# A change to a kernel

A Trainium2 kernel in Tile. Each change is traced through the code before it is run; then its result is given, and at the end why.

## The inputs

From the reference program:

~~~python
D_MODEL = 1024
BATCH = 1
SEQ = 1024
DEPTH = 2
RET_HEADS = 4
RET_HEAD_DIM = 128
RET_CHUNK = 128
DSA_HEADS = 8
DSA_HEAD_DIM = 64
DSA_PATTERNS = ((128, 1), (512, 4), (2048, 16))
DSA_BLOCK = 128
T5_BUCKETS = 32
T5_MAX_DIST = 2048
MLSTM_HEADS = 4
MLSTM_HEAD_DIM = 256
MLSTM_CHUNK = 128
MLSTM_CONV = 4
D_FF = 2816
FFN_CONV = 3
LN_EPS = 1e-5
DEEPNORM_ALPHA = (2.0 * DEPTH) ** 0.25
DEEPNORM_BETA = (8.0 * DEPTH) ** -0.25
N_EVEN = (DEPTH + 1) // 2
N_ODD = DEPTH // 2
RET_W = RET_HEADS * RET_HEAD_DIM
DSA_W = DSA_HEADS * DSA_HEAD_DIM
MIX_W_EVEN = RET_W + DSA_W
EVEN_IN = 4 * RET_W + 3 * DSA_W
EVEN_SPLITS = (RET_W, 2 * RET_W, 3 * RET_W, 4 * RET_W, 4 * RET_W + DSA_W, 4 * RET_W + 2 * DSA_W)
MLSTM_W = MLSTM_HEADS * MLSTM_HEAD_DIM
ODD_IN = 4 * MLSTM_W + 2 * MLSTM_HEADS
ODD_SPLITS = (2 * MLSTM_W, 3 * MLSTM_W, 4 * MLSTM_W)
kernel_name = "hybrid_retention_dilated_mlstm_deepnorm"
_drawn_inputs = setup_inputs
def setup_inputs(seed: int = 0) -> dict:
    key = jax.random.key(seed)
    ks = jax.random.split(key, 16)
    f32 = jnp.float32
    def nrm(k, shape, scale):
        return jax.random.normal(k, shape, f32) * scale
    d_in = D_MODEL ** -0.5
    x = nrm(ks[0], (BATCH, SEQ, D_MODEL), 1.0)
    even_scale = np.ones(EVEN_IN, np.float32)
    even_scale[2 * RET_W:3 * RET_W] = DEEPNORM_BETA
    even_scale[4 * RET_W + 2 * DSA_W:] = DEEPNORM_BETA
    even_w_in = nrm(ks[1], (N_EVEN, D_MODEL, EVEN_IN), d_in) * jnp.asarray(even_scale)
    even_w_out = nrm(ks[2], (N_EVEN, MIX_W_EVEN, D_MODEL), MIX_W_EVEN ** -0.5 * DEEPNORM_BETA)
    rel_bias = nrm(ks[3], (T5_BUCKETS, DSA_HEADS), 0.5)
    odd_scale = np.ones(ODD_IN, np.float32)
    odd_scale[2 * MLSTM_W:3 * MLSTM_W] = DEEPNORM_BETA
    odd_w_in = nrm(ks[4], (N_ODD, D_MODEL, ODD_IN), d_in) * jnp.asarray(odd_scale)
    i_bias = nrm(ks[5], (N_ODD, MLSTM_HEADS), 0.1)
    f_bias = jnp.linspace(3.0, 6.0, MLSTM_HEADS, dtype=f32) + nrm(ks[6], (N_ODD, MLSTM_HEADS), 0.1)
    odd_gate_b = jnp.concatenate([i_bias, f_bias], axis=-1)
    odd_conv_w = nrm(ks[7], (N_ODD, MLSTM_CONV, 2 * MLSTM_W), MLSTM_CONV ** -0.5)
    odd_w_out = nrm(ks[8], (N_ODD, MLSTM_W, D_MODEL), MLSTM_W ** -0.5 * DEEPNORM_BETA)
    ffn_w_up = nrm(ks[9], (DEPTH, D_MODEL, 2 * D_FF), d_in * DEEPNORM_BETA)
    ffn_conv_w = nrm(ks[10], (DEPTH, FFN_CONV, D_FF), FFN_CONV ** -0.5)
    ffn_conv_b = nrm(ks[11], (DEPTH, D_FF), 0.02)
    ffn_w_down = nrm(ks[12], (DEPTH, D_FF, D_MODEL), D_FF ** -0.5 * DEEPNORM_BETA)
    ln_g = 1.0 + nrm(ks[13], (DEPTH, 2, D_MODEL), 0.02)
    ln_b = nrm(ks[14], (DEPTH, 2, D_MODEL), 0.02)
    return {"x": x, "even_w_in": even_w_in, "even_w_out": even_w_out, "rel_bias": rel_bias, "odd_w_in": odd_w_in, "odd_gate_b": odd_gate_b, "odd_conv_w": odd_conv_w, "odd_w_out": odd_w_out, "ffn_w_up": ffn_w_up, "ffn_conv_w": ffn_conv_w, "ffn_conv_b": ffn_conv_b, "ffn_w_down": ffn_w_down, "ln_g": ln_g, "ln_b": ln_b}
def setup_inputs(seed=0):
    import zlib
    import numpy as np
    out = dict(_drawn_inputs(seed))
    spreads = {}
    factors = {'rel_bias': 7.818, 'odd_conv_w': 42.984, 'ffn_conv_b': 8.0, 'odd_w_out': 2.743}
    for name, (base, spread) in spreads.items():
        noise = np.random.default_rng([zlib.crc32(name.encode()), seed]).standard_normal(out[name].shape)
        drawn = base * np.exp(spread * noise) if base else spread * noise
        out[name] = __import__('jax').numpy.asarray(drawn.astype(out[name].dtype))
    for name, factor in factors.items():
        out[name] = (out[name] * factor).astype(out[name].dtype)
    return out
~~~

## The kernel

This version passes the check below. Parts that the changes do not touch are left out, as marked.

~~~python
import math
from contextlib import ExitStack, contextmanager
import numpy as np
import concourse.bass as bass
import concourse.tile as tile
from concourse import mybir
from concourse.masks import make_identity
F32 = mybir.dt.float32
F32R = mybir.dt.float32r
AF = mybir.ActivationFunctionType
ALU = mybir.AluOpType
PSUM = bass.MemoryType.PSUM
DRAM = bass.MemoryType.DRAM
P = 128
S = 1024
D = 1024
NT = S // P
KT = D // P
HALF = 512
DEPTH = 2
RET_HEADS = 4
DSA_HEADS = 8
ML_HEADS = 4
ML_DIM = 256
# ... lines 25 to 29 left out
VLEN = S + P - 1
GROUP = 3
LAG = 2
def shape_tables():
# ... lines 34 to 38 left out
    ctab = np.concatenate([cos, cos], 0)
    stab = np.concatenate([-sin, sin], 0)
# ... lines 41 to 46 left out
    qw = np.exp(lg[:, None] * (idx + 1)[None, :]).astype(f32)
    qw = np.broadcast_to(qw.reshape(1, -1), (P, RET_HEADS * P))
# ... lines 49 to 54 left out
    ret = np.concatenate([ctab, stab, dec, qw, kw], 1).astype(f32)
# ... lines 56 to 64 left out
    onehot[bucket, np.arange(VLEN)] = (times > 0).astype(f32)
    nlog = np.where(times > 0, -np.log(np.maximum(times, 1)), BIG).astype(f32)
    nlog = np.broadcast_to(nlog, (DSA_HEADS, VLEN))
    return {
# ... lines 69 to 74 stand in the diff
        pool = lambda name, **kw: ctx.enter_context(tc.tile_pool(name=name, **kw))
        self.const = pool("const", bufs=1)
        self.opp = pool("opp", bufs=1)
# ... lines 78 to 84 stand in the diff
        make_identity(nc, self.ident)
        self.half = self.const.tile([P, 1], F32, name="half")
        nc.gpsimd.memset(self.half, -0.5)
# ... lines 88 to 98 stand in the diff
    def split(self, raw, shape, tag, pool=None):
        nc, pool = self.nc, pool or self.wp
        hi = pool.tile(shape, F32R, name=f"{tag}h", tag=f"{tag}h")
        lo = pool.tile(shape, F32R, name=f"{tag}l", tag=f"{tag}l")
        nc.scalar.copy(out=hi, in_=raw)
        nc.vector.tensor_sub(out=lo, in0=raw, in1=hi)
        return hi, lo
    def split_slab(self, raw):
        return [self.split(raw[:, 4 * b:4 * b + 4, :], [P, 4, P], "w") for b in range(2)]
    def cols(self, w, c0):
        raw = self.rawp.tile([P, KT, P], F32, name="raw", tag="raw")
        self.nc.sync.dma_start(out=raw, in_=w[:, c0:c0 + P].rearrange("(k p) c -> p k c", p=P))
        return self.split_slab(raw)
    def project(self, slab, name="pj"):
        nc = self.nc
        ps = self.pj.tile([P, S], F32, name=name, tag="pj")
        for h in range(2):
            c = slice(h * HALF, (h + 1) * HALF)
# ... lines 117 to 122 stand in the diff
        for k in range(4):
            nc.tensor.matmul(ps, lhsT=ah[:, k, :], rhs=bh[:, k, :], start=start and k == 0, stop=False)
            nc.tensor.matmul(ps, lhsT=ah[:, k, :], rhs=bl[:, k, :], start=False, stop=False)
            nc.tensor.matmul(ps, lhsT=al[:, k, :], rhs=bh[:, k, :], start=False, stop=stop and k == 3)
    def to_operand(self, xt, t):
        nc = self.nc
        c = slice(t * P, (t + 1) * P)
        for g in range(2):
            ps = self.pst("xT")
            for j in range(4):
                k = 4 * g + j
                nc.tensor.transpose(out=ps[:, j * P:(j + 1) * P], in_=xt[:, k * P:(k + 1) * P], identity=self.ident)
            v = ps.rearrange("p (j c) -> p j c", c=P)
            nc.scalar.copy(out=self.op_hi[:, 4 * g:4 * g + 4, c], in_=v)
# ... lines 137 to 143 stand in the diff
        nc.tensor.transpose(out=ps[:, 0:n], in_=rows[0:n, :], identity=self.ident[0:n, 0:n])
        out = self.const.tile([P, n], F32, name=name)
        nc.vector.tensor_copy(out=out, in_=ps[:, 0:n])
        return out
    def rstd(self, var, n):
        nc = self.nc
        ve = self.small.tile([P, n], F32, name="ve", tag=f"ve{n}")
        nc.vector.tensor_scalar_add(out=ve, in0=var, scalar1=EPS)
        r = self.small.tile([P, n], F32, name="rs", tag=f"rs{n}")
        nc.gpsimd.tensor_tensor(out=r, in0=ve, in1=self.half.to_broadcast([P, n]), op=ALU.pow)
        return r
    def norm_tile(self, x, gb):
        nc = self.nc
        st = self.small.tile([P, 12], F32, name="st", tag="st")
        for h in range(2):
            nc.vector.bn_stats(out=st[:, 6 * h:6 * h + 6], in_=x[:, h * HALF:(h + 1) * HALF])
        mv = self.small.tile([P, 2], F32, name="mv", tag="mv")
# ... lines 161 to 164 left out
    def load_gb(self, pool, tag, g, b):
        out = []
        for ap in (g, b):
            t = pool.tile([P, D], F32, name="gb", tag=tag)
# ... lines 169 to 181 stand in the diff
            for dh in range(2):
                dc = slice(dh * HALF, (dh + 1) * HALF)
                w = []
                for kk in range(KT // 2):
                    raw = self.rawp.tile([P, 2, HALF], F32, name="raw", tag="raw")
                    nc.sync.dma_start(out=raw, in_=w_out[2 * kk * P:(2 * kk + 2) * P, dc].rearrange("(k p) c -> p k c", p=P))
                    w.append(self.split(raw, [P, 2, HALF], "d", dp))
                for t in range(NT):
                    tt = slice(t * P, (t + 1) * P)
                    if dh == 0:
# ... lines 192 to 203 stand in the diff
                        nc.sync.dma_start(out=x_after[tt, :], in_=xs[t])
                        if t >= LAG:
                            self.to_operand(xs[t - LAG], t - LAG)
            for t in range(NT - LAG, NT):
                self.to_operand(xs[t], t)
    def combine(self, cp, tp):
        nc = self.nc
        q = lambda kh, th: tuple(o[:, 4 * kh:4 * kh + 4, th * HALF:(th + 1) * HALF] for o in (self.op_hi, self.op_lo))
        b11, b21, b12, b22 = q(0, 0), q(1, 0), q(0, 1), q(1, 1)
# ... lines 213 to 221 stand in the diff
            v1, v, e = tmp("v1"), tmp("v"), tmp("e")
            eng.tensor_sub(out=v1, in0=at(b12, 0), in1=at(b11, 0))
            eng.tensor_sub(out=e, in0=at(b12, 1), in1=at(b11, 1))
            eng.tensor_add(out=v1, in0=v1, in1=e)
            put(t1, v1)
            eng.tensor_sub(out=v, in0=at(b22, 0), in1=v1)
            eng.tensor_add(out=v, in0=v, in1=at(b22, 1))
            put(t2, v)
            v3, e = tmp("v3"), tmp("e")
            eng.tensor_sub(out=v3, in0=at(b22, 0), in1=at(b12, 0))
            eng.tensor_sub(out=e, in0=at(b22, 1), in1=at(b12, 1))
            eng.tensor_add(out=v3, in0=v3, in1=e)
            put(t3, v3)
            eng.tensor_sub(out=v, in0=at(b21, 0), in1=v)
            eng.tensor_add(out=v, in0=v, in1=at(b21, 1))
            put(b12, v)
        return b11, b21, b22, t1, t2, t3, b12
    def pair_raw(self, w, c0):
        raws = []
        for b in range(2):
            raw = self.rawp.tile([P, 4, 2 * P], F32, name="raw", tag="raw")
            self.nc.sync.dma_start(out=raw, in_=w[4 * b * P:4 * (b + 1) * P, c0:c0 + 2 * P].rearrange("(k p) c -> p k c", p=P))
            raws.append(raw)
        return [[raws[b][:, :, a * P:(a + 1) * P] for b in range(2)] for a in range(2)]
# ... lines 246 to 258 stand in the diff
        b11, b21, b22, t1, t2, t3, nt4 = B
        A = self.pair_raw(w, c0)
        part = lambda v: self.split(v, [P, 4, P], "w")
        tmp = lambda n: tp.tile([P, 4, P], F32, name=n, tag="s")
        first, second = slice(0, HALF), slice(HALF, S)
        s1, s2, s3 = tmp("s1"), tmp("s2"), tmp("s3")
        nc.gpsimd.tensor_add(out=s1, in0=A[1][0], in1=A[1][1])
        nc.gpsimd.tensor_sub(out=s2, in0=s1, in1=A[0][0])
        nc.gpsimd.tensor_sub(out=s3, in0=A[0][0], in1=A[1][0])
        c1, u2, u3, u4 = (tp.tile([P, HALF], F32, name=n, tag="c") for n in ("c1", "u2", "u3", "u4"))
        def times(x, y):
            ps = self.pst("up")
            self.product(ps, part(x), y, True, True)
            return ps
        nc.scalar.copy(out=c1, in_=times(A[0][0], b11))
# ... lines 274 to 276 left out
        ps = times(s1, t1)
# ... lines 278 to 283 left out
    def ffn(self, layer, x_dram, w_up, conv_w, conv_b, w_down, gb_of, out):
        nc, tc = self.nc, self.tc
        par = self.row_table(
# ... lines 287 to 290 left out
        tile4 = lambda n: self.xp.tile([P, S], F32, name=n, tag="xs")
        with tc.tile_pool(name="comb", bufs=1) as cp, tc.tile_pool(name="tmp", bufs=3) as tp:
            B = None
            def pair(c0, out):
# ... lines 295 to 317 left out
        with tc.tile_pool(name="act", bufs=6) as ap, tc.tile_pool(name="gb", bufs=2) as gp:
# ... lines 319 to 321 left out
            xs = []
            for t in range(NT):
                xs.append(tile4("xs"))
                nc.sync.dma_start(out=xs[t], in_=x_dram[t * P:(t + 1) * P, :])
            for n in sizes:
# ... lines 327 to 330 left out
                    raw = self.rawp.tile([P, S], F32, name="raw", tag="raw")
                    nc.sync.dma_start(out=raw, in_=act[f])
                    acts.append(self.split(raw, [P, S], "a", ap))
                    raw = self.rawp.tile([P, D], F32, name="raw", tag="raw")
# ... lines 335 to 337 left out
                for t in range(NT):
                    tt = slice(t * P, (t + 1) * P)
                    for dh in range(2):
# ... lines 341 to 347 left out
                        if fs[0] == 0:
                            nc.vector.scalar_tensor_tensor(out=xs[t][:, dc], in0=xs[t][:, dc], scalar=ALPHA, in1=ps, op0=ALU.mult, op1=ALU.add)
                        else:
                            nc.vector.tensor_add(out=xs[t][:, dc], in0=xs[t][:, dc], in1=ps)
                    if last:
                        self.norm_tile(xs[t], gb)
                        nc.sync.dma_start(out=out[tt, :], in_=xs[t])
                        if layer + 1 < DEPTH and t >= LAG:
                            self.to_operand(xs[t - LAG], t - LAG)
                if last and layer + 1 < DEPTH:
                    for t in range(NT - LAG, NT):
                        self.to_operand(xs[t], t)
    def even_mixer(self, w_in, rel_bias, t_onehot, t_nlog, t_ret):
# ... lines 361 to 368 stand in the diff
                nc.scalar.dma_start(out=rb, in_=rel_bias)
                nc.scalar.dma_start(out=oh, in_=t_onehot)
                nc.scalar.dma_start(out=nl, in_=t_nlog)
                for c0 in range(0, VLEN, HALF):
                    n = min(HALF, VLEN - c0)
                    ps = self.pst("bias")
# ... lines 375 to 413 stand in the diff
            row = bass.AP(vd.tensor, vd.offset + (2 * pair + hh) * VLEN, [[1, P], [1, S]])
            nc.sync.dma_start(out=bt, in_=row)
            bias.append(bt)
        heads = (slice(0, 64), slice(64, P))
        probs, pts = {}, {}
        def logits(i):
            n = P * (i + 1)
            ps = [self.pj.tile([P, S], F32, name="s", tag="pj") for _ in heads]
            for c0 in range(0, n, HALF):
                m = min(HALF, n - c0)
                for hh, hp in enumerate(heads):
                    nc.tensor.matmul(ps[hh][:, c0:c0 + m], lhsT=qT[hp, i * P:(i + 1) * P], rhs=kT[hp, c0:c0 + m], start=True, stop=True)
            for hh in range(2):
                p = dp.tile([P, S], F32, name="p", tag="p", bufs=3)
                mn = self.small.tile([P, 1], F32, name="mn", tag="mn")
                nc.vector.tensor_tensor_reduce(
                    out=p[:, 0:n], in0=ps[hh][:, 0:n], in1=bias[hh][:, S - n:], op0=ALU.add, op1=ALU.min,
                    scale=1.0, scalar=3.0e38, accum_out=mn)
                den = self.small.tile([P, 1], F32, name="den", tag="den")
                nc.scalar.activation(out=p[:, 0:n], in_=p[:, 0:n], func=AF.Exp, scale=-1.0, bias=mn, accum_out=den)
                rd = self.small.tile([P, 1], F32, name="rd", tag="rd")
                nc.vector.reciprocal(out=rd, in_=den)
                nc.gpsimd.tensor_scalar_mul(out=p[:, 0:n], in0=p[:, 0:n], scalar1=rd)
                probs[i, hh] = p
# ... lines 438 to 451 stand in the diff
            ps = pts["o"][:, (i % 4) * P:(i % 4 + 1) * P]
            for j in range(i + 1):
                for hh, hp in enumerate(heads):
                    nc.tensor.matmul(ps[hp, :], lhsT=v[:, j, hp], rhs=pts[i, hh][:, j, :], start=j == 0, stop=j == i)
            if i % 4 == 3:
                nc.scalar.copy(out=c3(y[:, (i - 3) * P:(i + 1) * P]), in_=c3(pts["o"])[:, :, ::-1])
# ... lines 458 to 502 stand in the diff
                n = 4 * b + j
                nc.tensor.transpose(out=ps[:, j * P:(j + 1) * P], in_=kT[:, n * P:(n + 1) * P], identity=self.ident)
            nc.scalar.activation(out=kt, in_=c3(ps), func=AF.Copy, scale=kw)
            ps = self.pst("sr")
            for j in range(4):
                c = slice((4 * b + j) * P, (4 * b + j + 1) * P)
                nc.tensor.matmul(ps[:, j * P:(j + 1) * P], lhsT=kT[:, c], rhs=qT[:, c], start=True, stop=True)
            sT = rp.tile([P, 4, P], F32, name="sT", tag="sT", bufs=2)
            nc.vector.tensor_mul(out=sT, in0=c3(ps), in1=dec.unsqueeze(1).to_broadcast([P, 4, P]))
            kv = self.pst("kv")
# ... lines 513 to 518 stand in the diff
                c = slice(n * P, (n + 1) * P)
# ... lines 520 to 526 stand in the diff
                        nc.vector.tensor_copy(out=r, in_=kv[:, jc])
# ... lines 528 to 533 stand in the diff
                nc.vector.bn_stats(out=st[:, j, :], in_=yp[:, j * P:(j + 1) * P])
                nc.vector.bn_aggr(out=mv[:, j, :], in_=st[:, j, :])
            rs = self.rstd(mv[:, :, 1], 4)
            yn = rp.tile([P, 4, P], F32, name="yn", tag="yn", bufs=2)
            for j in range(4):
                nc.vector.tensor_scalar(out=yn[:, j, :], in0=yp[:, j * P:(j + 1) * P], scalar1=mv[:, j, 0:1], scalar2=rs[:, j:j + 1], op0=ALU.subtract, op1=ALU.mult)
# ... lines 540 to 548 stand in the diff
        tab = gp.tile([P, (1 + H) * P], F32, name="otab")
        nc.sync.dma_start(out=tab, in_=t_odd)
        raw = self.rawp.tile([P, KT, P], F32, name="raw", tag="raw")
        nc.gpsimd.memset(raw, 0.0)
        for r0, c0 in ((0, g0), (32, g0 + H)):
            nc.sync.dma_start(out=raw[:, :, r0:r0 + H], in_=w_in[:, c0:c0 + H].rearrange("(k p) c -> p k c", p=P))
        gbias = gp.tile([P, 1], F32, name="gbias")
        nc.sync.dma_start(out=gbias[0:H, :], in_=gate_b[0:H].unsqueeze(1))
# ... lines 557 to 563 stand in the diff
        nc.vector.tensor_scalar(out=f[mid], in0=ps[mid], scalar1=gbias[mid], scalar2=0.0, op0=ALU.add, op1=ALU.min)
# ... lines 565 to 571 stand in the diff
        nc.vector.tensor_tensor_scan(out=a[lo], data0=m[lo], data1=f[lo], initial=0.0, op0=ALU.mult, op1=ALU.add)
        G = row("G")
        nc.gpsimd.memset(G, 0.0)
        nc.vector.tensor_sub(out=G[lo], in0=li[lo], in1=a[lo])
        nc.vector.memset(m[lo], 0.0)
        nc.vector.tensor_copy(out=c3(m[lo])[:, 1:NT, 0:1], in_=c3(a[lo])[:, 0:NT - 1, P - 1:P])
        mx = gp.tile([P, S], F32, name="mx")
        nc.vector.tensor_tensor_scan(out=mx[lo], data0=m[lo], data1=G[lo], initial=0.0, op0=ALU.add, op1=ALU.max)
        mp = gp.tile([H, NT], F32, name="mp")
        nc.vector.memset(mp, 0.0)
        nc.vector.tensor_add(out=mp[:, 1:NT], in0=c3(mx[lo])[:, 0:NT - 1, P - 1], in1=c3(a[lo])[:, 0:NT - 1, P - 1])
        t = row("t")
# ... lines 584 to 593 left out
        gt = gp.tile([P, NT, 4, H], F32, name="gt")
        for t0 in range(0, NT, 4):
# ... lines 596 to 599 left out
        aold = gp.tile([P, H, NT], F32, name="aold")
        ps = self.pst("aold")
        for h in range(H):
            nc.tensor.matmul(ps[:, h * NT:(h + 1) * NT], lhsT=tab[0:H, (1 + h) * P:(2 + h) * P], rhs=last, start=True, stop=True)
        nc.vector.tensor_copy(out=aold, in_=ps[:, 0:H * NT].rearrange("p (h n) -> p h n", h=H))
        nc.vector.tensor_scalar_mul(out=mx[lo], in0=mx[lo], scalar1=-1.0)
        return tab, mx, gt, aold
    def conv_silu(self, ps, out, par, f, n, taps):
        nc = self.nc
        col = lambda k: par[:, k * n + f:k * n + f + 1]
# ... lines 610 to 612 left out
        nc.scalar.activation(out=out, in_=out, func=AF.Silu)
    def odd_mixer(self, w_in, gate_b, conv_w, t_odd):
        nc, tc = self.nc, self.tc
# ... lines 616 to 631 stand in the diff
                ps = self.project(self.cols(w_in, f * P), "qk")
# ... lines 633 to 653 stand in the diff
            ps = self.pst("mxb")
            nc.tensor.matmul(ps, lhsT=tab[0:H, (1 + h) * P:(2 + h) * P], rhs=mx[0:H, bc], start=True, stop=True)
            E = gp.tile([P, 4, P], F32, name="E", tag="E", bufs=1)
            nc.vector.tensor_tensor(out=E, in0=c3(ps), in1=tab[:, 0:P].unsqueeze(1).to_broadcast([P, 4, P]), op=ALU.add)
            for j in range(4):
                nc.scalar.activation(out=E[:, j, :], in_=E[:, j, :], func=AF.Exp, bias=gt[:, 4 * b + j, 0, h:h + 1])
            ps = self.pst("sm_")
            for j in range(4):
                c = slice((4 * b + j) * P, (4 * b + j + 1) * P)
                for d in range(2):
# ... lines 664 to 669 stand in the diff
                num = gp.tile([P, ML_DIM + 1], F32, name="num", tag="num", bufs=2)
                if n > 0:
                    pi = self.pst("inter")
                    for d in range(2):
                        nc.tensor.matmul(pi[:, 0:ML_DIM + 1], lhsT=qT[d][:, c], rhs=state[:, d, :], start=d == 0, stop=d == 1)
                    nc.scalar.activation(out=num, in_=pi[:, 0:ML_DIM + 1], func=AF.Copy, scale=gt[:, n, 1, h:h + 1])
                pn = self.pst("intra")
                nc.tensor.matmul(pn[:, 0:ML_DIM + 1], lhsT=E[:, j, :], rhs=v[:, n, :], start=True, stop=True)
                if n > 0:
                    nc.vector.tensor_add(out=num, in0=num, in1=pn[:, 0:ML_DIM + 1])
                else:
                    nc.vector.tensor_copy(out=num, in_=pn[:, 0:ML_DIM + 1])
# ... lines 682 to 688 left out
                if n < NT - 1:
                    ps = self.pst("ktm")
                    for d in range(2):
                        nc.tensor.transpose(out=ps[:, d * P:(d + 1) * P], in_=kT[d][:, c], identity=self.ident)
                    kt = gp.tile([P, ML_DIM], F32, name="ktm", tag="ktm", bufs=2)
                    nc.scalar.activation(out=kt, in_=ps[:, 0:ML_DIM], func=AF.Copy, scale=gt[:, n, 2, h:h + 1])
                    new = gp.tile([P, 2, ML_DIM + 1], F32, name="state", tag="state", bufs=2)
                    for d in range(2):
                        kv = self.pst("kvm")
                        nc.tensor.matmul(kv[:, 0:ML_DIM + 1], lhsT=kt[:, d * P:(d + 1) * P], rhs=v[:, n, :], start=True, stop=True)
                        if n == 0:
                            nc.vector.tensor_copy(out=new[:, d, :], in_=kv[:, 0:ML_DIM + 1])
# ... lines 701 to 712 stand in the diff
        m = Trunk(tc, ctx, cd)
        x0 = a["x"][0]
        out = a["out"][0]
        x1, x2 = (m.dram.tile([S, D], F32, name=n) for n in ("x1", "x2"))
# ... lines 717 to 735 stand in the diff
def kernel(**inputs):
    import concourse.bacc as bacc
    from concourse.bass_utils import run_bass_kernel_spmd
# ... lines 739 to 741 left out
    for name, arr in [(n, inputs[n]) for n in _INS] + list(tables.items()):
# ... lines 743 to 750 left out
~~~

## The check

Each version is built for the chip and then run in the instruction-level simulator with its race detector on. The run must end, and the outputs must be finite and agree with the reference within bounds. A version can fail by a data race, a semaphore race, a deadlock, NaN or inf, wrong values, a read of memory that it has not written, or a refusal by the build. The simulator fills memory that was never written with NaN and refuses most reads of bytes that still belong to an earlier tile. Tile gives a tile its slot at its first write; tiles of one tag take their slots in the order in which the code first writes them, while other ready work may be reordered; a deadlock over slots is found when the kernel is built.

## Change 1, to the kernel above

~~~diff
--- before.py
+++ after.py
@@ -69,6 +69,16 @@
         "t_ret": np.ascontiguousarray(ret), "t_odd": np.ascontiguousarray(odd),
         "t_onehot": onehot, "t_nlog": np.ascontiguousarray(nlog),
     }, cd
+def c3(a):
+    return a.rearrange("p (n c) -> p n c", c=P)
+def drain(steps):
+    for _ in steps:
+        pass
+def interleave(steps, other, most=S):
+    for i, _ in enumerate(steps):
+        if i < most:
+            next(other, None)
+    drain(other)
 class Trunk:
     def __init__(self, tc, ctx, cd):
         self.tc, self.nc, self.ctx, self.cd = tc, tc.nc, ctx, cd
@@ -78,7 +88,7 @@
         self.rawp = pool("rawp", bufs=4)
         self.wp = pool("wp", bufs=7)
         self.xp = pool("xp", bufs=8)
-        self.small = pool("small", bufs=6)
+        self.small = pool("small", bufs=4)
         self.dram = pool("dram", bufs=1, space=DRAM)
         nc = self.nc
         self.ident = self.const.tile([P, P], F32, name="ident")
@@ -88,11 +98,10 @@
         self.op_hi = self.opp.tile([P, KT, S], F32R, name="op_hi")
         self.op_lo = self.opp.tile([P, KT, S], F32R, name="op_lo")
     @contextmanager
-    def psum(self, wide, narrow):
+    def psum(self, **pools):
         with ExitStack() as ctx:
-            if wide:
-                self.pj = ctx.enter_context(self.tc.tile_pool(name="pj", bufs=wide, space=PSUM))
-            self.sm = ctx.enter_context(self.tc.tile_pool(name="sm", bufs=narrow, space=PSUM))
+            for name, bufs in pools.items():
+                setattr(self, name, ctx.enter_context(self.tc.tile_pool(name=name, bufs=bufs, space=PSUM)))
             yield
     def pst(self, name="sm"):
         return self.sm.tile([P, HALF], F32, name=name, tag="sm")
@@ -117,6 +126,12 @@
             for b in range(2):
                 self.product(ps[:, c], slab[b], (self.op_hi[:, 4 * b:4 * b + 4, c], self.op_lo[:, 4 * b:4 * b + 4, c]), b == 0, b == 1)
         return ps
+    def project_half(self, slab, h, name="pr"):
+        ps = self.pr.tile([P, HALF], F32, name=name, tag="pr")
+        c = slice(h * HALF, (h + 1) * HALF)
+        for b in range(2):
+            self.product(ps, slab[b], (self.op_hi[:, 4 * b:4 * b + 4, c], self.op_lo[:, 4 * b:4 * b + 4, c]), b == 0, b == 1)
+        return ps
     def product(self, ps, a, b, start, stop):
         nc = self.nc
         (ah, al), (bh, bl) = a, b
@@ -137,7 +152,7 @@
             nc.vector.tensor_sub(out=self.op_lo[:, 4 * g:4 * g + 4, c], in0=v, in1=self.op_hi[:, 4 * g:4 * g + 4, c])
     def row_table(self, src, n, name):
         nc = self.nc
-        rows = self.const.tile([P, P], F32, name=f"{name}_rows")
+        rows = self.const.tile([P, P], F32, name="rows", tag="rows")
         for r0, ap in src:
             nc.sync.dma_start(out=rows[r0:r0 + ap.shape[0], :], in_=ap)
         ps = self.pst("rows")
@@ -169,13 +184,13 @@
             self.nc.sync.dma_start(out=t, in_=ap.partition_broadcast(P))
             out.append(t)
         return out
-    def mixer_out(self, y, w_out, x_dram, gb_of, x_after):
+    def mixer_out(self, y, w_out, x_dram, gb_of, x_after, order):
         nc, tc = self.nc, self.tc
         with tc.tile_pool(name="outw", bufs=4) as dp, tc.tile_pool(name="outg", bufs=2) as gp:
             gb = self.load_gb(gp, "gb", *gb_of)
             for h in range(2):
                 c = slice(h * HALF, (h + 1) * HALF)
-                for k in range(KT):
+                for k in order:
                     nc.scalar.copy(out=self.op_hi[:, k, c], in_=y[k][:, c])
                     nc.vector.tensor_sub(out=self.op_lo[:, k, c], in0=y[k][:, c], in1=self.op_hi[:, k, c])
             xs = [None] * NT
@@ -192,12 +207,12 @@
                         xs[t] = self.xp.tile([P, D], F32, name="xs", tag="xs")
                         nc.sync.dma_start(out=xs[t], in_=x_dram[tt, :])
                     ps = self.pst("mix")
-                    for k in range(KT):
+                    for i, k in enumerate(order):
                         hi, lo = w[k // 2]
                         hi, lo = hi[:, k % 2, :], lo[:, k % 2, :]
-                        nc.tensor.matmul(ps, lhsT=self.op_hi[:, k, tt], rhs=hi, start=k == 0, stop=False)
+                        nc.tensor.matmul(ps, lhsT=self.op_hi[:, k, tt], rhs=hi, start=i == 0, stop=False)
                         nc.tensor.matmul(ps, lhsT=self.op_hi[:, k, tt], rhs=lo, start=False, stop=False)
-                        nc.tensor.matmul(ps, lhsT=self.op_lo[:, k, tt], rhs=hi, start=False, stop=k == KT - 1)
+                        nc.tensor.matmul(ps, lhsT=self.op_lo[:, k, tt], rhs=hi, start=False, stop=i == KT - 1)
                     nc.vector.scalar_tensor_tensor(out=xs[t][:, dc], in0=xs[t][:, dc], scalar=ALPHA, in1=ps, op0=ALU.mult, op1=ALU.add)
                     if dh == 1:
                         self.norm_tile(xs[t], gb)
@@ -213,9 +228,9 @@
         new = lambda n: tuple(cp.tile([P, 4, HALF], F32R, name=f"{n}{i}") for i in "hl")
         t1, t2, t3 = new("t1"), new("t2"), new("t3")
         for k in range(4):
-            eng = nc.vector if k % 2 else nc.gpsimd
+            eng, tag = (nc.gpsimd, "c") if k == 0 else (nc.vector, "s")
             at = lambda o, i: o[i][:, k, :]
-            tmp = lambda n: tp.tile([P, HALF], F32, name=n, tag="s")
+            tmp = lambda n: tp.tile([P, HALF], F32, name=n, tag=tag)
             def put(dst, v):
                 nc.scalar.copy(out=at(dst, 0), in_=v)
                 eng.tensor_sub(out=at(dst, 1), in0=v, in1=at(dst, 0))
@@ -246,13 +261,13 @@
     def pair_direct(self, w, c0, out):
         nc = self.nc
         A = self.pair_raw(w, c0)
-        for a in range(2):
-            slab = [self.split(A[a][b], [P, 4, P], "w") for b in range(2)]
-            for th in range(2):
-                c = slice(th * HALF, (th + 1) * HALF)
+        slabs = [[self.split(A[a][b], [P, 4, P], "w") for b in range(2)] for a in range(2)]
+        for th in range(2):
+            c = slice(th * HALF, (th + 1) * HALF)
+            for a in range(2):
                 ps = self.pst("up")
                 for b in range(2):
-                    self.product(ps, slab[b], (self.op_hi[:, 4 * b:4 * b + 4, c], self.op_lo[:, 4 * b:4 * b + 4, c]), b == 0, b == 1)
+                    self.product(ps, slabs[a][b], (self.op_hi[:, 4 * b:4 * b + 4, c], self.op_lo[:, 4 * b:4 * b + 4, c]), b == 0, b == 1)
                 nc.scalar.copy(out=out[a][:, c], in_=ps)
     def pair_seven(self, w, c0, out, B, tp):
         nc = self.nc
@@ -361,8 +376,8 @@
         nc, tc = self.nc, self.tc
         y = [None] * KT
         vd = self.dram.tile([DSA_HEADS, VLEN], F32, name="vd")
-        with tc.tile_pool(name="u", bufs=7) as up:
-            with tc.tile_pool(name="bias0", bufs=1) as bp:
+        with tc.tile_pool(name="u", bufs=7) as up, tc.tile_pool(name="uh", bufs=2) as uh:
+            with tc.tile_pool(name="bias0", bufs=1) as bp, self.psum(sm=2):
                 rb = bp.tile([32, DSA_HEADS], F32, name="rb")
                 oh = bp.tile([32, VLEN], F32, name="oh")
                 nl = bp.tile([DSA_HEADS, VLEN], F32, name="nl")
@@ -375,39 +390,53 @@
                     nc.tensor.matmul(ps[0:DSA_HEADS, 0:n], lhsT=rb, rhs=oh[:, c0:c0 + n], start=True, stop=True)
                     nc.vector.scalar_tensor_tensor(out=nl[:, c0:c0 + n], in0=ps[0:DSA_HEADS, 0:n], scalar=-1.0, in1=nl[:, c0:c0 + n], op0=ALU.mult, op1=ALU.add)
                 nc.scalar.dma_start(out=vd, in_=nl)
-            with tc.tile_pool(name="dsa", bufs=1) as dp:
-                for pair in range(DSA_HEADS // 2):
-                    y[4 + pair] = self.dsa_pair(pair, w_in, up, dp, vd)
-            with tc.tile_pool(name="ret", bufs=1) as rp:
+            pairs, rets = DSA_HEADS // 2, RET_HEADS
+            have = {}
+            with tc.tile_pool(name="dsa", bufs=1) as dp, self.psum(pj=2, pr=1, sm=3):
+                drain(self.dsa_inputs(0, w_in, up, uh, have))
+                for pair in range(pairs):
+                    nxt = self.dsa_inputs(pair + 1, w_in, up, uh, have) if pair + 1 < pairs else iter(())
+                    y[4 + pair] = self.xp.tile([P, S], F32, name="yd", tag="xs")
+                    interleave(self.dsa_core(pair, have[pair], y[4 + pair], dp, vd), nxt)
+            with tc.tile_pool(name="ret", bufs=1) as rp, self.psum(pr=3, sm=5):
                 tab = rp.tile([P, 2 * S + 2 * RET_HEADS * P + RET_HEADS], F32, name="rtab")
                 nc.sync.dma_start(out=tab, in_=t_ret)
-                for h in range(RET_HEADS):
-                    y[h] = self.ret_head(h, w_in, up, rp, tab)
+                drain(self.ret_inputs(0, w_in, up, uh, tab, have))
+                for h in range(rets):
+                    nxt = self.ret_inputs(h + 1, w_in, up, uh, tab, have) if h + 1 < rets else iter(())
+                    y[h] = have["r", h]["g"]
+                    interleave(self.ret_core(h, have["r", h], y[h], rp, tab), nxt)
         return y
-    def to_tokens(self, src, dst_of):
-        nc = self.nc
-        for t0 in range(0, NT, 4):
-            ps = self.pst("tok")
-            for j in range(4):
-                nc.tensor.transpose(out=ps[:, j * P:(j + 1) * P], in_=src[:, (t0 + j) * P:(t0 + j + 1) * P], identity=self.ident)
-            nc.vector.tensor_copy(out=dst_of(t0), in_=ps.rearrange("p (j c) -> p j c", c=P))
-    def dsa_pair(self, pair, w_in, up, dp, vd):
+    def to_tokens(self, src, dst):
+        nc = self.nc
+        ps = self.pst("tok")
+        for j in range(4):
+            nc.tensor.transpose(out=ps[:, j * P:(j + 1) * P], in_=src[:, j * P:(j + 1) * P], identity=self.ident)
+        nc.vector.tensor_copy(out=dst, in_=ps.rearrange("p (j c) -> p j c", c=P))
+    def dsa_inputs(self, pair, w_in, up, uh, have):
         nc = self.nc
         base = 4 * RET_HEADS * P
         w = DSA_HEADS * 64
-        ps = self.project(self.cols(w_in, base + pair * P), "qd")
-        qT = up.tile([P, S], F32, name="qT", tag="u")
-        c3 = lambda a: a.rearrange("p (n c) -> p n c", c=P)
-        nc.scalar.mul(out=c3(qT), in_=c3(ps)[:, :, ::-1], mul=-0.125)
-        ps = self.project(self.cols(w_in, base + w + pair * P), "kd")
-        kT = up.tile([P, S], F32, name="kT", tag="u")
-        nc.vector.tensor_copy(out=kT, in_=ps)
-        ps = self.project(self.cols(w_in, base + 2 * w + pair * P), "vd")
-        vT = up.tile([P, S], F32, name="vT", tag="u")
-        nc.scalar.copy(out=vT, in_=ps)
-        v = up.tile([P, NT, P], F32, name="v", tag="u")
-        self.to_tokens(vT, lambda t0: v[:, t0:t0 + 4, :])
-        y = self.xp.tile([P, S], F32, name="yd", tag="xs")
+        tile4 = lambda n: up.tile([P, S], F32, name=n, tag="u")
+        have[pair] = {}
+        for i, n in enumerate("qkv"):
+            slab = self.cols(w_in, base + i * w + pair * P)
+            dst = have[pair][n] = tile4(n)
+            for h in range(2):
+                c = slice(h * HALF, (h + 1) * HALF)
+                ps = self.project_half(slab, h)
+                if n == "q":
+                    nc.scalar.mul(out=c3(dst[:, c]), in_=c3(ps)[:, :, ::-1], mul=-0.125)
+                elif n == "k":
+                    nc.vector.tensor_copy(out=dst[:, c], in_=ps)
+                else:
+                    vT = uh.tile([P, HALF], F32, name="vT", tag="uh")
+                    nc.scalar.copy(out=vT, in_=ps)
+                    self.to_tokens(vT, c3(dst[:, c]))
+                yield
+    def dsa_core(self, pair, src, y, dp, vd):
+        nc = self.nc
+        qT, kT, v = src["q"], src["k"], c3(src["v"])
         bias = []
         for hh in range(2):
             bt = dp.tile([P, S], F32, name="bias", tag="bias", bufs=2)
@@ -438,14 +467,14 @@
         def transposed(i):
             for hh in range(2):
                 p = probs[i, hh]
-                pt = pts[i, hh] = dp.tile([P, NT, P], F32, name="pt", tag="pt", bufs=3)
+                pt = pts[i, hh] = dp.tile([P, NT, P], F32, name="pt", tag="pt", bufs=2)
                 for j0 in range(0, i + 1, 4):
                     nj = min(4, i + 1 - j0)
                     ps = self.pst("pT")
                     for j in range(j0, j0 + nj):
                         nc.tensor.transpose(out=ps[:, (j - j0) * P:(j - j0 + 1) * P], in_=p[:, j * P:(j + 1) * P], identity=self.ident)
                     eng = nc.scalar.copy if (hh + j0 // 4) % 2 else nc.vector.tensor_copy
-                    eng(out=pt[:, j0:j0 + nj, :], in_=ps[:, 0:nj * P].rearrange("p (j c) -> p j c", c=P))
+                    eng(out=pt[:, j0:j0 + nj, :], in_=c3(ps[:, 0:nj * P]))
         def values(i):
             if i % 4 == 0:
                 pts["o"] = self.pst("o")
@@ -458,45 +487,48 @@
         for i in range(NT + 2):
             if i < NT:
                 logits(i)
+            if i >= 2:
+                values(i - 2)
             if 1 <= i <= NT:
                 transposed(i - 1)
-            if i >= 2:
-                values(i - 2)
-        return y
-    def ret_head(self, h, w_in, up, rp, tab):
+            yield
+    def ret_inputs(self, h, w_in, up, uh, tab, have):
         nc = self.nc
         w = RET_HEADS * P
-        ctab, stab = tab[:, 0:S], tab[:, S:2 * S]
+        tile4 = lambda n: up.tile([P, S], F32, name=n, tag="u")
+        got = have["r", h] = {}
+        for n, c0 in (("k", w), ("v", 2 * w), ("q", 0), ("g", 3 * w)):
+            slab = self.cols(w_in, c0 + h * P)
+            dst = got[n] = self.xp.tile([P, S], F32, name="yr", tag="xs") if n == "g" else tile4(n)
+            for half in range(2):
+                c = slice(half * HALF, (half + 1) * HALF)
+                ps = self.project_half(slab, half)
+                if n in "kq":
+                    sw = uh.tile([P, HALF], F32, name="sw", tag="uh")
+                    nc.vector.tensor_mul(out=dst[:, c], in0=ps, in1=tab[:, c])
+                    nc.scalar.copy(out=sw[0:64, :], in_=ps[64:P, :])
+                    nc.scalar.copy(out=sw[64:P, :], in_=ps[0:64, :])
+                    nc.vector.tensor_mul(out=sw, in0=sw, in1=tab[:, S + half * HALF:S + (half + 1) * HALF])
+                    nc.vector.tensor_add(out=dst[:, c], in0=dst[:, c], in1=sw)
+                elif n == "v":
+                    vT = uh.tile([P, HALF], F32, name="vT", tag="uh")
+                    nc.scalar.copy(out=vT, in_=ps)
+                    self.to_tokens(vT, c3(dst[:, c]))
+                else:
+                    nc.scalar.activation(out=dst[:, c], in_=ps, func=AF.Silu)
+                yield
+    def ret_core(self, h, src, y, rp, tab):
+        nc = self.nc
+        w = RET_HEADS * P
         dec = tab[:, 2 * S + h * P:2 * S + (h + 1) * P]
         qw = tab[:, 2 * S + w + h * P:2 * S + w + (h + 1) * P]
         kw = tab[:, 2 * S + 2 * w + h:2 * S + 2 * w + h + 1]
-        def rotated(c0, name):
-            ps = self.project(self.cols(w_in, c0 + h * P), name)
-            out = up.tile([P, S], F32, name=f"{name}T", tag="u")
-            sw = up.tile([P, S], F32, name="sw", tag="u")
-            nc.vector.tensor_mul(out=out, in0=ps, in1=ctab)
-            nc.scalar.copy(out=sw[0:64, :], in_=ps[64:P, :])
-            nc.scalar.copy(out=sw[64:P, :], in_=ps[0:64, :])
-            nc.vector.tensor_mul(out=sw, in0=sw, in1=stab)
-            nc.vector.tensor_add(out=out, in0=out, in1=sw)
-            return out
-        kT = rotated(w, "k")
-        ps = self.project(self.cols(w_in, 2 * w + h * P), "vr")
-        vT = up.tile([P, S], F32, name="vT", tag="u")
-        nc.scalar.copy(out=vT, in_=ps)
-        v = up.tile([P, NT, P], F32, name="v", tag="u")
-        self.to_tokens(vT, lambda t0: v[:, t0:t0 + 4, :])
-        qT = rotated(0, "q")
-        qTw = up.tile([P, S], F32, name="qTw", tag="u")
-        c3 = lambda a: a.rearrange("p (n c) -> p n c", c=P)
-        nc.vector.tensor_mul(out=c3(qTw), in0=c3(qT), in1=qw.unsqueeze(1).to_broadcast([P, NT, P]))
-        ps = self.project(self.cols(w_in, 3 * w + h * P), "g")
-        gate = up.tile([P, S], F32, name="gate", tag="u")
-        nc.scalar.activation(out=gate, in_=ps, func=AF.Silu)
-        y = self.xp.tile([P, S], F32, name="yr", tag="xs")
+        qT, kT, v = src["q"], src["k"], c3(src["v"])
         r_prev = None
         for b in range(2):
             bc = slice(b * HALF, (b + 1) * HALF)
+            qTw = rp.tile([P, HALF], F32, name="qTw", tag="qTw", bufs=2)
+            nc.gpsimd.tensor_mul(out=c3(qTw), in0=c3(qT[:, bc]), in1=qw.unsqueeze(1).to_broadcast([P, 4, P]))
             kt = rp.tile([P, 4, P], F32, name="kt", tag="kt", bufs=2)
             ps = self.pst("kt")
             for j in range(4):
@@ -513,6 +545,7 @@
             for j in range(4):
                 if 4 * b + j < NT - 1:
                     nc.tensor.matmul(kv[:, j * P:(j + 1) * P], lhsT=kt[:, j, :], rhs=v[:, 4 * b + j, :], start=True, stop=True)
+            yield
             yp = self.pst("yr")
             for j in range(4):
                 n = 4 * b + j
@@ -520,7 +553,7 @@
                 jc = slice(j * P, (j + 1) * P)
                 nc.tensor.matmul(yp[:, jc], lhsT=sT[:, j, :], rhs=v[:, n, :], start=True, stop=n == 0)
                 if n > 0:
-                    nc.tensor.matmul(yp[:, jc], lhsT=qTw[:, c], rhs=r_prev, start=False, stop=True)
+                    nc.tensor.matmul(yp[:, jc], lhsT=qTw[:, jc], rhs=r_prev, start=False, stop=True)
                 if n < NT - 1:
                     r = rp.tile([P, P], F32, name="r", tag="r", bufs=3)
                     if n == 0:
@@ -528,6 +561,7 @@
                     else:
                         nc.vector.scalar_tensor_tensor(out=r, in0=r_prev, scalar=self.cd[h], in1=kv[:, jc], op0=ALU.mult, op1=ALU.add)
                     r_prev = r
+                yield
             st = self.small.tile([P, 4, 6], F32, name="str", tag="str")
             mv = self.small.tile([P, 4, 2], F32, name="mvr", tag="mvr")
             for j in range(4):
@@ -540,9 +574,9 @@
             ps = self.pst("yT")
             for j in range(4):
                 nc.tensor.transpose(out=ps[:, j * P:(j + 1) * P], in_=yn[:, j, :], identity=self.ident)
-            nc.vector.tensor_mul(out=y[:, bc], in0=ps, in1=gate[:, bc])
-        return y
-    def odd_gates(self, w_in, gate_b, t_odd, up, gp):
+            nc.vector.tensor_mul(out=y[:, bc], in0=ps, in1=y[:, bc])
+            yield
+    def odd_gates(self, w_in, gate_b, t_odd, gp):
         nc = self.nc
         H = ML_HEADS
         g0 = 4 * ML_HEADS * ML_DIM
@@ -557,7 +591,7 @@
         nc.sync.dma_start(out=gbias[32:32 + H, :], in_=gate_b[H:2 * H].unsqueeze(1))
         ps = self.project(self.split_slab(raw), "gates")
         lo, mid = slice(0, H), slice(32, 32 + H)
-        row = lambda n: up.tile([P, S], F32, name=n, tag="u")
+        row = lambda n: self.xp.tile([P, S], F32, name=n, tag="xs")
         li, f, e = row("li"), row("f"), row("e")
         nc.vector.tensor_scalar_add(out=li[lo], in0=ps[lo], scalar1=gbias[lo])
         nc.scalar.activation(out=e[mid], in_=ps[mid], func=AF.Abs, bias=gbias[mid])
@@ -565,7 +599,6 @@
         nc.scalar.activation(out=e[mid], in_=e[mid], func=AF.Exp, scale=-1.0)
         nc.scalar.activation(out=e[mid], in_=e[mid], func=AF.Ln, bias=1.0)
         nc.vector.tensor_sub(out=f[lo], in0=f[mid], in1=e[mid])
-        c3 = lambda a: a.rearrange("p (n c) -> p n c", c=P)
         m, a = row("m"), row("a")
         nc.vector.memset(m[lo], 1.0)
         nc.vector.memset(c3(m[lo])[:, :, 0:1], 0.0)
@@ -616,16 +649,18 @@
         y = []
         par = self.row_table([(0, conv_w.rearrange("k (f p) -> (k f) p", p=P))], 64, "oddconv")
         with tc.tile_pool(name="ou", bufs=8) as up, tc.tile_pool(name="og", bufs=1) as gp:
-            gates = self.odd_gates(w_in, gate_b, t_odd, up, gp)
+            gates = self.odd_gates(w_in, gate_b, t_odd, gp)
+            have = {}
+            inputs = lambda h: self.ml_inputs(h, w_in, par, up, gp, have) if h < ML_HEADS else iter(())
+            drain(inputs(0))
             for h in range(ML_HEADS):
-                y += self.ml_head(h, w_in, par, gates, up, gp)
+                y += have[h][3]
+                interleave(self.ml_core(h, have[h], gates, gp), inputs(h + 1), 6)
         return y
-    def ml_head(self, h, w_in, par, gates, up, gp):
-        nc = self.nc
-        tab, mx, gt, aold = gates
-        H, W = ML_HEADS, ML_HEADS * ML_DIM
-        c3 = lambda a: a.rearrange("p (n c) -> p n c", c=P)
-        qk = []
+    def ml_inputs(self, h, w_in, par, up, gp, have):
+        nc = self.nc
+        W = ML_HEADS * ML_DIM
+        qk, og = [], []
         for part in range(2):
             for d in range(2):
                 f = part * 8 + 2 * h + d
@@ -633,21 +668,28 @@
                 t = up.tile([P, S], F32, name="qk", tag="u")
                 self.conv_silu(ps, t, par, f, 16, 4)
                 qk.append(t)
-        qT, kT = qk[0:2], qk[2:4]
+                yield
+        for d in range(2):
+            ps = self.project(self.cols(w_in, 3 * W + (2 * h + d) * P), "om")
+            o = self.xp.tile([P, S], F32, name="ym", tag="xs")
+            nc.scalar.activation(out=o, in_=ps, func=AF.Sigmoid)
+            og.append(o)
+            yield
         v = gp.tile([P, NT, ML_DIM + 1], F32, name="v", tag="v")
+        have[h] = qk[0:2], qk[2:4], v, og
         nc.gpsimd.memset(v[:, :, ML_DIM:], 1.0)
         for d in range(2):
             ps = self.project(self.cols(w_in, 2 * W + (2 * h + d) * P), "vm")
-            vT = up.tile([P, S], F32, name="vT", tag="u")
-            nc.scalar.copy(out=vT, in_=ps)
-            self.to_tokens(vT, lambda t0: v[:, t0:t0 + 4, d * P:(d + 1) * P])
-        og, y = [], []
-        for d in range(2):
-            ps = self.project(self.cols(w_in, 3 * W + (2 * h + d) * P), "om")
-            o = up.tile([P, S], F32, name="og", tag="u")
-            nc.scalar.activation(out=o, in_=ps, func=AF.Sigmoid)
-            og.append(o)
-            y.append(self.xp.tile([P, S], F32, name="ym", tag="xs"))
+            for b in range(2):
+                vT = gp.tile([P, HALF], F32, name="vT", tag="vT", bufs=1)
+                nc.scalar.copy(out=vT, in_=ps[:, b * HALF:(b + 1) * HALF])
+                self.to_tokens(vT, v[:, 4 * b:4 * b + 4, d * P:(d + 1) * P])
+            yield
+    def ml_core(self, h, src, gates, gp):
+        nc = self.nc
+        tab, mx, gt, aold = gates
+        qT, kT, v, y = src
+        H = ML_HEADS
         state = None
         for b in range(2):
             bc = slice(b * HALF, (b + 1) * HALF)
@@ -664,6 +706,7 @@
                     nc.tensor.matmul(ps[:, j * P:(j + 1) * P], lhsT=kT[d][:, c], rhs=qT[d][:, c], start=d == 0, stop=d == 1)
             nc.vector.scalar_tensor_tensor(out=E, in0=c3(ps), scalar=1.0 / 16.0, in1=E, op0=ALU.mult, op1=ALU.mult)
             yb = gp.tile([P, 4, ML_DIM], F32, name="yb", tag="yb")
+            yield
             for j in range(4):
                 n = 4 * b + j
                 c = slice(n * P, (n + 1) * P)
@@ -701,12 +744,12 @@
                         else:
                             nc.vector.scalar_tensor_tensor(out=new[:, d, :], in0=state[:, d, :], scalar=aold[:, h, n:n + 1], in1=kv[:, 0:ML_DIM + 1], op0=ALU.mult, op1=ALU.add)
                     state = new
+                yield
             for d in range(2):
                 ps = self.pst("yTm")
                 for j in range(4):
                     nc.tensor.transpose(out=ps[:, j * P:(j + 1) * P], in_=yb[:, j, d * P:(d + 1) * P], identity=self.ident)
-                nc.vector.tensor_mul(out=y[d][:, bc], in0=ps, in1=og[d][:, bc])
-        return y
+                nc.vector.tensor_mul(out=y[d][:, bc], in0=ps, in1=y[d][:, bc])
 def build(tc, a, cd):
     nc = tc.nc
     with ExitStack() as ctx:
@@ -717,19 +760,19 @@
         m.act = m.dram.tile([NF, P, S], F32, name="act")
         ln = lambda l, i: (a["ln_g"][l, i], a["ln_b"][l, i])
         ffn = lambda l, dst: m.ffn(l, x1, a["ffn_w_up"][l], a["ffn_conv_w"][l], a["ffn_conv_b"][l], a["ffn_w_down"][l], ln(l, 1), dst)
-        with m.psum(2, 4):
+        with m.psum(sm=6):
             for t in range(NT):
                 xt = m.xp.tile([P, D], F32, name="x0", tag="xs")
                 nc.sync.dma_start(out=xt, in_=x0[t * P:(t + 1) * P, :])
                 m.to_operand(xt, t)
-            y = m.even_mixer(a["even_w_in"][0], a["rel_bias"], a["t_onehot"], a["t_nlog"], a["t_ret"])
-            m.mixer_out(y, a["even_w_out"][0], x0, ln(0, 0), x1)
-        with m.psum(0, 8):
+        y = m.even_mixer(a["even_w_in"][0], a["rel_bias"], a["t_onehot"], a["t_nlog"], a["t_ret"])
+        with m.psum(sm=8):
+            m.mixer_out(y, a["even_w_out"][0], x0, ln(0, 0), x1, (4, 5, 6, 7, 0, 1, 2, 3))
             ffn(0, x2)
-        with m.psum(2, 4):
+        with m.psum(pj=2, sm=4):
             y = m.odd_mixer(a["odd_w_in"][0], a["odd_gate_b"][0], a["odd_conv_w"][0], a["t_odd"])
-            m.mixer_out(y, a["odd_w_out"][0], x2, ln(1, 0), x1)
-        with m.psum(0, 8):
+        with m.psum(sm=8):
+            m.mixer_out(y, a["odd_w_out"][0], x2, ln(1, 0), x1, range(KT))
             ffn(1, out)
 _INS = ["x", "even_w_in", "even_w_out", "rel_bias", "odd_w_in", "odd_gate_b", "odd_conv_w", "odd_w_out",
         "ffn_w_up", "ffn_conv_w", "ffn_conv_b", "ffn_w_down", "ln_g", "ln_b"]
~~~

### Trace

1. The diff, in order.
 - New `c3`, `drain`, `interleave`; `small` goes from 6 buffers to 4; `psum(**pools)` sets `pj`, `pr`, `sm` by name.
 - `project_half` writes a one-bank `pr` tile.
 - `row_table`: the tables share one `const` slot, tag `rows`.
 - `mixer_out` takes `order`, which sets the copy order and `start`/`stop`.
 - `combine`: k=0 on GpSimd with tag `c`, the others on VectorE with tag `s`. `pair_direct`: four split tiles held, th outside a.
 - Even mixer: input and core generators, half tiles `uh`, `pt` 3 to 2, `values` before `transposed`, `qTw` per half on GpSimd, gate held in y.
 - Odd mixer: gate rows move from `u` to `xs`; `ml_inputs`/`ml_core`, `vT` half tile, sigmoid in y.
 - `build`: new PSUM blocks.

2. PSUM banks. A `[P, S]` F32 tile is 4 KiB, so two banks. DSA: pj 2×2 + pr 1 + sm 3 = 8. Retention: 3+5 = 8. Odd: 4+4 = 8. The bias block has 2, the others 6 or 8. Is a stale pool attribute used? The even mixer calls `project_half` and `pst`, and `self.pj` only in `logits` inside the `pj=2` block; `odd_mixer` sets pj again before `project`. `mixer_out` and `row_table` use `sm`, open at each call. This closes.

3. `project_half`: six-row loops of three matmuls run under `b == 0` and k=0 as start, b=1 and k=3 as stop. One group of 512 F32 columns fills one bank. The chunks of op_hi match those of `project`. The q reversal is within each 128 columns, so halves give the same values.

4. DSA order. Trip i=2: `logits(2)`, `values(0)` reads `pts[0,*]` written in trip 1, then `transposed(1)` writes two `pt` tiles into slots that `values(0)` releases. Two slots suffice. Trip 8: values(6), transposed(7). Trip 9: values(7). Nothing is read unwritten.
 Can `p` with 3 slots lock? At trip i, p(i,1) needs p(i-1,0) freed by `transposed(i-1)`, later in code. That transposition needs pt slots (freed by `values(i-2)`) and sm slots, neither dependent on p(i,1). VectorE can be given other ready work first. In sm, one slot stays with `o` for four trips and two rotate between pT and tok; each is freed by its copy. pr=1 is freed by each half's evacuation. No cycle.

5. `u`, 7 slots. Pair p holds q, k, v; pair p+1 fills three more while core p runs: six. Pair p+2 starts after core p has been traced, whose readers release three. Retention has the same count. `vT`/`sw` in `uh` are short lived with two slots.

6. `xs`, 8 slots. The x0 tiles are freed by `to_operand`. Then four `yd` and four `yr` make eight, all kept until `mixer_out` copies them into op_hi/op_lo. The new x tiles wait only on those copies, which wait only on the last projections. No lock.

7. Retention core. `qTw` is SBUF to SBUF on GpSimd, with PSUM untouched, as the Trainium skill's PSUM page demands of that engine. Its index becomes `qTw[:, jc]`, which is chunk 4b+j. The zero-stride operand is a read. `y` is first written by `func=AF.Silu` for both halves in `ret_inputs`, complete before the core is traced, then `y[:, bc] = ps * y[:, bc]`: one PSUM input, elementwise on the same address, so no later half is disturbed. In sm=5, `kv` and `yp` stay across yields, leaving three for kt, sr, yT and tok. `kv` is unwritten in column block 3 of b=1, and the read is guarded by `n < NT - 1`.
 Rotation: `tab[:, c]` is the cosine half, `tab[:, S + half * HALF:...]` the sine half. Correct.

8. `mixer_out`: order (4..7, 0..3) indexes `w[k // 2]`, `k % 2` and op_hi by k, with start on i=0 and stop on i=7. Each k appears once, so the sum is the same up to rounding.

9. `combine`, tag `s`: first writes v1, e, v, then v3 (the first e's slot is free once e has been added to v1), then e (v1's slot is free after `put(t1, v1)` and the sub). Three slots do. k=0 does the same in `c`. b12's chunk is overwritten by the last `put`, after its readers. Tile orders the write-after-read.

10. `pair_direct`: four `w` tiles in seven slots; a next pair takes three and waits for one, released by matmuls already traced. Output columns and halves are unchanged.

11. `rows`: bufs=1, freed by the transpose before the next table's DMA. The `n` rows transposed are those loaded.

12. Odd mixer. The printed rows are li, f, e, m, a, G, t: seven, in eight slots, as many as `u` had. `odd_gates` returns only tab, mx, gt, aold, so rows die there and the eight `ym` tiles can follow. Whether the left-out lines of `odd_gates` name `up` is not shown.
 `ou` has eight slots: four qk of head h and four of h+1. The core yields 10 times; `most=6` advances q0, q1, k0, k1, o0, o1. The seventh `next`, in `drain`, allocates `v` (one slot) after the core's last read has been traced. `have[h]` is set there, before `y += have[h][3]`. No reversed first-write order on `v`.
 y holds the sigmoid, full width, before `ml_core` multiplies it in place.

13. Space, odd block, the fullest: op 65,536, rawp 16,384, wp 28,672, xp 32,768, ou 32,768, printed `og` tiles about 32,100: about 208,200 bytes, plus about 2,000 of const and 4 × about 450 of small: near 212,000 against about 212,800. That is too near to settle with lines left out. As a difference: +2,048 for `vT`, up to -1,024 for two fewer `rows`, about -900 for small, and less again for any hidden small tags. The change is about zero against a version that builds. The retention block comes to about 206,400 before const, smaller. The question stays slightly open, leaning to fit.

14. Weighing. No printed line leads to a certain fault. The riskiest new access is the `pt` pair with two slots, closed by `values(i - 2)` being traced before `transposed(i - 1)`; next is the single `v`, closed by `most` = 6. What remains is the narrow space margin of the odd block. The forecast is that the version passes.

Verdict before the run: it passes the check (chance of passing: 82 in 100).

### Result

The version passed the check.

## Why change 1 passed

A near version deadlocked:

~~~text
DeadlockException: Deadlock detected!
Tile v_11553 (needed by I-11554, InstMemset from kernel.py::679) is waiting for a slot of tag 'v' (without tag= or offset=, a tile's tag is its name) of pool 'og' (bufs=1); all of that tag's slots are held by v_10843.
Tile inter_11732 (needed by I-11733, InstMatmult from kernel.py::716) is waiting for a slot of tag 'sm' of pool 'sm' (bufs=4); all of that tag's slots are held by tok_11616, tok_11624, tok_11717, tok_11725.
[cut]
~~~

From that version to this one:

~~~diff
--- before.py
+++ after.py
@@ -75,7 +75,8 @@
     for _ in steps:
         pass
-def interleave(steps, other):
-    for _ in steps:
-        next(other, None)
+def interleave(steps, other, most=S):
+    for i, _ in enumerate(steps):
+        if i < most:
+            next(other, None)
     drain(other)
 class Trunk:
@@ -655,5 +656,5 @@
             for h in range(ML_HEADS):
                 y += have[h][3]
-                interleave(self.ml_core(h, have[h], gates, gp), inputs(h + 1))
+                interleave(self.ml_core(h, have[h], gates, gp), inputs(h + 1), 6)
         return y
     def ml_inputs(self, h, w_in, par, up, gp, have):
~~~

The risky buffer is `v`: tag `v` sits in `og`, a `bufs=1` pool, and each head's `ml_inputs` writes a new one. `ml_core` yields 10 times (one before the `for j` loop and four in it, per `b`). `ml_inputs` yields six times before it reaches `nc.gpsimd.memset(v[:, :, ML_DIM:], 1.0)`. `if i < most` with `most` 6 therefore stops after q0, q1, k0, k1, o0, o1; the seventh `next` falls in `drain(other)`, after every `rhs=v[:, n, :]` read of the current head is in the code.

In the near version the seventh `next` came at the core's seventh yield, after n=4, with the reads for n=5 to 7 still to come. The message shows the ring: the `InstMemset` needs tag `v`, held by `v_10843`. All four `sm` slots hold `tok` tiles, whose copies by `to_tokens` go into the waiting `v`. `inter_11732` wants an `sm` slot; it comes before the remaining reads of the old `v` that would release it.

The deciding rule comes from the code and message: a one-slot tag's next tile may be written only after the old tile's readers, and those readers must not need slots held behind the new tile.

On a chip. No chip run of this version is shown, and a pass in the simulator leaves that open.

The trace in hindsight. Step 12 decided it: 10 yields, six advances, `v` allocated in `drain` after the core's last read. It did not follow the `tok` tiles filling `sm`, which the near message shows.

Step 3 is false where it says "six-row loops of three matmuls": the loop is `for k in range(4)`, four trips of three matmuls, run once for each of the slab's two halves. Step 2 is false where it says that `odd_mixer` sets `pj` again: `with m.psum(pj=2, sm=4):` in `build` does, around the call. Step 6 says that the copies into `op_hi` and `op_lo` wait "only on the last projections"; they also read `y[k]`, so they wait on the cores that finish it, which leaves its conclusion as it is.

Step 14 ranked the `pt` pair above `v`; the near version broke at `v`.

Step 12's doubt about `up` in left-out lines of `odd_gates`, and step 13's margin against about 212,800 bytes, rested on unprinted lines; the pass settles both for this build. The recounted sums of step 13 agree within its own "about".

To carry over. When a generator that fills the next stage's tiles is interleaved with the current stage, count the yields to find at which trip a one-slot tile is rewritten, and check that every reader of the old tile is already in the code, including the PSUM slots its readers still need.
